# A change to a kernel

A Trainium2 kernel in raw Bass for eight cores. Each change is traced through the code before it is run; then its result is given, and at the end why.

## The reference

~~~python
import jax, jax.numpy as jnp
from jax import lax
import numpy as np
D_MODEL = 1024
BATCH = 32
SEQ = 2048
DEPTH = 2
N_Q_HEADS = 8
N_KV_HEADS = 2
HEAD_DIM = 64
WINDOW = 128
ATTN_BLOCK = 128
ATTN_WIDTH = N_Q_HEADS * HEAD_DIM
KV_WIDTH = N_KV_HEADS * HEAD_DIM
CONV_WIDTH = D_MODEL - ATTN_WIDTH
CONV_KERNEL = 31
IN0_WIDTH = ATTN_WIDTH + 2 * KV_WIDTH + 2 * CONV_WIDTH
POOL_WINDOWS = (2, 4, 8, 16)
POOL_WIDTH = D_MODEL // 2
POOL_GROUP = POOL_WIDTH // len(POOL_WINDOWS)
SGU_WIDTH = D_MODEL - POOL_WIDTH
SGU_HEADS = 4
SGU_HEAD_DIM = SGU_WIDTH // SGU_HEADS
SGU_CHUNK = 128
IN1_WIDTH = POOL_WIDTH + 2 * SGU_WIDTH
D_FF = -(-(8 * D_MODEL) // (3 * 256)) * 256
N_EVEN = (DEPTH + 1) // 2
N_ODD = DEPTH // 2
EPS = 1e-5
kernel_name = "hybrid_swa_conformer_pool_sgu"
def rms_norm(x, g):
    xf = x.astype(jnp.float32)
    y = xf * lax.rsqrt(jnp.mean(xf * xf, axis=-1, keepdims=True) + EPS)
    return (y * g.astype(jnp.float32)).astype(x.dtype)
def layer_norm(x, g, b):
    xf = x.astype(jnp.float32)
    mu = jnp.mean(xf, axis=-1, keepdims=True)
    var = jnp.mean(jnp.square(xf - mu), axis=-1, keepdims=True)
    y = (xf - mu) * lax.rsqrt(var + EPS)
    return (y * g.astype(jnp.float32) + b.astype(jnp.float32)).astype(x.dtype)
def sliding_window_attention(q, k, v, sinks):
    B, S = q.shape[0], q.shape[1]
    nb = S // ATTN_BLOCK
    G = N_Q_HEADS // N_KV_HEADS
    qb = q.reshape(B, nb, ATTN_BLOCK, N_KV_HEADS, G, HEAD_DIM)
    kb = k.reshape(B, nb, ATTN_BLOCK, N_KV_HEADS, HEAD_DIM)
    vb = v.reshape(B, nb, ATTN_BLOCK, N_KV_HEADS, HEAD_DIM)
    def with_prev(t):
        prev = jnp.pad(t, ((0, 0), (1, 0), (0, 0), (0, 0), (0, 0)))[:, :-1]
        return jnp.concatenate([prev, t], axis=2)
    kw, vw = with_prev(kb), with_prev(vb)
    logits = jnp.einsum('bnqkgd,bnskd->bnkgqs', qb, kw).astype(jnp.float32) * (HEAD_DIM ** -0.5)
    qi = jnp.arange(ATTN_BLOCK)[:, None]
    r = jnp.arange(2 * ATTN_BLOCK)[None, :]
    dist = qi + ATTN_BLOCK - r
    band = (dist >= 0) & (dist < WINDOW)
    key_pos = jnp.arange(nb)[:, None, None] * ATTN_BLOCK + r[None] - ATTN_BLOCK
    mask = band[None] & (key_pos >= 0)
    logits = jnp.where(mask[None, :, None, None], logits, -jnp.inf)
    sink = sinks.astype(jnp.float32).reshape(1, 1, N_KV_HEADS, G, 1, 1)
    m = jnp.maximum(jnp.max(logits, axis=-1, keepdims=True), sink)
    p = jnp.exp(logits - m)
    probs = p / (jnp.sum(p, axis=-1, keepdims=True) + jnp.exp(sink - m))
    out = jnp.einsum('bnkgqs,bnskd->bnqkgd', probs.astype(v.dtype), vw)
    return out.reshape(B, S, ATTN_WIDTH)
def conformer_conv(c, conv_w, conv_b, ln_g, ln_b):
    a, gate = jnp.split(c, 2, axis=-1)
    h = a * jax.nn.sigmoid(gate)
    h = lax.conv_general_dilated(
        h, conv_w[:, None, :].astype(h.dtype), window_strides=(1,),
        padding=[(CONV_KERNEL - 1, 0)],
        dimension_numbers=('NWC', 'WIO', 'NWC'),
        feature_group_count=CONV_WIDTH) + conv_b
    h = layer_norm(h, ln_g, ln_b)
    return jax.nn.silu(h)
def multiscale_pool(z, w_pool, scale):
    S = z.shape[1]
    zf = z.astype(jnp.float32)
    cs = jnp.cumsum(zf, axis=1)
    t = jnp.arange(S)
    outs = []
    for g, w in enumerate(POOL_WINDOWS):
        lo, hi = g * POOL_GROUP, (g + 1) * POOL_GROUP
        c = cs[..., lo:hi]
        prev = jnp.pad(c, ((0, 0), (w, 0), (0, 0)))[:, :S]
        cnt = jnp.minimum(t + 1, w).astype(jnp.float32)[:, None]
        pooled = (c - prev) / cnt - zf[..., lo:hi]
        outs.append(jnp.einsum('bsc,cd->bsd', pooled.astype(z.dtype), w_pool[g]))
    return jnp.concatenate(outs, axis=-1) * scale
def chunked_spatial_gating(z, ln_g, ln_b, w_s, b_s):
    B, S = z.shape[0], z.shape[1]
    u, v = jnp.split(jax.nn.gelu(z), 2, axis=-1)
    v = layer_norm(v, ln_g, ln_b)
    nc = S // SGU_CHUNK
    vc = v.reshape(B, nc, SGU_CHUNK, SGU_HEADS, SGU_HEAD_DIM)
    causal = jnp.tril(jnp.ones((SGU_CHUNK, SGU_CHUNK), dtype=bool))
    w = jnp.where(causal[None], w_s, jnp.zeros_like(w_s))
    mixed = jnp.einsum('gts,bcsgh->bctgh', w, vc) + b_s.T[None, None, :, :, None]
    return u * mixed.reshape(B, S, SGU_WIDTH)
def swiglu(h, w_gate, w_up, w_down):
    return (jax.nn.silu(h @ w_gate) * (h @ w_up)) @ w_down
def setup_inputs(seed: int = 0) -> dict:
    key = jax.random.key(seed)
    ks = jax.random.split(key, 24)
    f32 = jnp.float32
    def nrm(k, shape, s):
        return jax.random.normal(k, shape, f32) * s
    def gain(k, shape):
        return 1.0 + 0.02 * jax.random.normal(k, shape, f32)
    return {
        'x': jax.random.normal(ks[0], (BATCH, SEQ, D_MODEL), f32),
        'mix_norm': gain(ks[1], (DEPTH, D_MODEL)),
        'a_w_in': nrm(ks[2], (N_EVEN, D_MODEL, IN0_WIDTH), D_MODEL ** -0.5),
        'a_b_in': nrm(ks[3], (N_EVEN, IN0_WIDTH), 0.02),
        'a_sinks': nrm(ks[4], (N_EVEN, N_Q_HEADS), 1.0),
        'a_conv_w': nrm(ks[5], (N_EVEN, CONV_KERNEL, CONV_WIDTH), CONV_KERNEL ** -0.5),
        'a_conv_b': nrm(ks[6], (N_EVEN, CONV_WIDTH), 0.02),
        'a_cln_g': gain(ks[7], (N_EVEN, CONV_WIDTH)),
        'a_cln_b': nrm(ks[8], (N_EVEN, CONV_WIDTH), 0.02),
        'a_w_out': nrm(ks[9], (N_EVEN, D_MODEL, D_MODEL), D_MODEL ** -0.5),
        'c_w_in': nrm(ks[10], (N_ODD, D_MODEL, IN1_WIDTH), D_MODEL ** -0.5),
        'c_w_pool': nrm(ks[11], (N_ODD, len(POOL_WINDOWS), POOL_GROUP, POOL_GROUP), POOL_GROUP ** -0.5),
        'c_pool_scale': gain(ks[12], (N_ODD, POOL_WIDTH)),
        'c_sln_g': gain(ks[13], (N_ODD, SGU_WIDTH)),
        'c_sln_b': nrm(ks[14], (N_ODD, SGU_WIDTH), 0.02),
        'c_w_s': nrm(ks[15], (N_ODD, SGU_HEADS, SGU_CHUNK, SGU_CHUNK), SGU_CHUNK ** -0.5),
        'c_b_s': gain(ks[16], (N_ODD, SGU_HEADS, SGU_CHUNK)),
        'c_w_out': nrm(ks[17], (N_ODD, D_MODEL, D_MODEL), D_MODEL ** -0.5),
        'ffn_norm': gain(ks[18], (DEPTH, D_MODEL)),
        'ffn_w_gate': nrm(ks[19], (DEPTH, D_MODEL, D_FF), D_MODEL ** -0.5),
        'ffn_w_up': nrm(ks[20], (DEPTH, D_MODEL, D_FF), D_MODEL ** -0.5),
        'ffn_w_down': nrm(ks[21], (DEPTH, D_FF, D_MODEL), D_FF ** -0.5),
        'final_norm': gain(ks[22], (D_MODEL,)),
    }
def reference(x, mix_norm, a_w_in, a_b_in, a_sinks, a_conv_w, a_conv_b, a_cln_g, a_cln_b, a_w_out,
              c_w_in, c_w_pool, c_pool_scale, c_sln_g, c_sln_b, c_w_s, c_b_s, c_w_out,
              ffn_norm, ffn_w_gate, ffn_w_up, ffn_w_down, final_norm):
    B, S = x.shape[0], x.shape[1]
    h = x
    for i in range(DEPTH):
        j = i // 2
        hn = rms_norm(h, mix_norm[i])
        if i % 2 == 0:
            z = hn @ a_w_in[j] + a_b_in[j]
            q = z[..., :ATTN_WIDTH].reshape(B, S, N_Q_HEADS, HEAD_DIM)
            k = z[..., ATTN_WIDTH:ATTN_WIDTH + KV_WIDTH].reshape(B, S, N_KV_HEADS, HEAD_DIM)
            v = z[..., ATTN_WIDTH + KV_WIDTH:ATTN_WIDTH + 2 * KV_WIDTH].reshape(B, S, N_KV_HEADS, HEAD_DIM)
            c = z[..., ATTN_WIDTH + 2 * KV_WIDTH:]
            attn = sliding_window_attention(q, k, v, a_sinks[j])
            conv = conformer_conv(c, a_conv_w[j], a_conv_b[j], a_cln_g[j], a_cln_b[j])
            h = h + jnp.concatenate([attn, conv], axis=-1) @ a_w_out[j]
        else:
            z = hn @ c_w_in[j]
            pool = multiscale_pool(z[..., :POOL_WIDTH], c_w_pool[j], c_pool_scale[j])
            sgu = chunked_spatial_gating(z[..., POOL_WIDTH:], c_sln_g[j], c_sln_b[j], c_w_s[j], c_b_s[j])
            h = h + jnp.concatenate([pool, sgu], axis=-1) @ c_w_out[j]
        h = h + swiglu(rms_norm(h, ffn_norm[i]), ffn_w_gate[i], ffn_w_up[i], ffn_w_down[i])
    return rms_norm(h, final_norm)
~~~

## The kernel

This version passes the check below. Parts that the changes do not touch are left out, as marked.

~~~python
import numpy as np
import concourse.bass as bass
import concourse.mybir as mybir
from concourse.bass_utils import run_bass_kernel_spmd
F32 = mybir.dt.float32
BF = mybir.dt.bfloat16
AF = mybir.ActivationFunctionType
ALU = mybir.AluOpType
AX = mybir.AxisListType
NCORES = 8
D = 1024
KD = 8
NF = 22
ST = 512
NB = 4
EPS = 1e-5
# ... lines 17 to 43 stand in the diff
    __slots__ = ("id", "stream", "emit", "deps", "sig", "cnt", "dma", "dsem", "dval", "tag", "cost", "lat", "succ",
                 "nrem", "ready", "fin", "table", "prio")
class Prog:
    STREAMS = ("pe", "act", "dve", "pool", "sp")
# ... lines 48 to 60 left out
    def _rng(ap):
# ... lines 62 to 81 left out
        S = a = L = 0
        free = [(abs(stp), cnt) for (stp, cnt) in dims[1:] if cnt > 1 and stp != 0]
# ... lines 84 to 121 left out
    def flush(self):
        buf = self.pebuf
        if not buf:
            return
        self.pebuf = []
        reads, writes, seen = [], [], set()
        for it, rd, w, c in buf:
            for lst, a in [(reads, x) for x in rd] + [(writes, w)]:
                r = self._rng(a)
                k = (lst is writes, r)
                if k not in seen:
                    seen.add(k)
                    lst.append(r)
        def emit(e, buf=buf):
            first = None
            ins = None
            for it, rd, w, c in buf:
                ins = it(e)
            return ins
        self.add("pe", emit, rr=reads, ww=writes, cost=sum(c for _, _, _, c in buf))
    def add(self, stream, emit, reads=(), writes=(), dma=False, is_out=False, cost=0.1, lat=0.0, table=None, rr=None,
# ... lines 143 to 152 left out
        op.dma = dma
# ... lines 154 to 157 left out
        op.cost = cost
# ... lines 159 to 190 left out
    def schedule(self):
# ... lines 192 to 200 left out
        free = {s: 0.0 for s in self.STREAMS}
# ... lines 202 to 264 left out
    def emit_all(self, block, sems, dsems):
# ... lines 266 to 282 left out
        def run_stream(s, eng):
            seen = {}
            for op in self.streams[s]:
# ... lines 286 to 298 left out
                for key, val in waits.items():
# ... lines 300 to 303 left out
                    eng.wait_ge(sem, val)
# ... lines 305 to 310 left out
            if s == "sp":
# ... lines 312 to 315 left out
                for (st_, di), val in fin.items():
                    eng.wait_ge(dsems[st_][di], val)
        @block.tensor
        def _(e):
            run_stream("pe", e)
        @block.scalar
        def _(e):
            run_stream("act", e)
        @block.vector
        def _(e):
            run_stream("dve", e)
        @block.gpsimd
        def _(e):
            run_stream("pool", e)
        @block.sync
        def _(e):
            run_stream("sp", e)
        self.nwaits = nwaits
def perm_q():
    idx = np.zeros(512, dtype=np.int64)
    for c in range(4):
        for half in range(2):
            for d in range(64):
                idx[c * 128 + half * 64 + d] = (half * 4 + c) * 64 + d
# ... lines 340 to 349 stand in the diff
    cst[:, K_IDENT:K_IDENT + 128] = np.eye(128, dtype=np.float32)
    qi = np.arange(128)[:, None]
    r = np.arange(256)[None, :]
    dist = qi + 128 - r
    band = (dist >= 0) & (dist < 128)
    NEG = -30000.0
    cst[:, K_MASK:K_MASK + 256] = np.where(band, 0.0, NEG)
    first = band & (r >= 128)
    cst[:, K_MASK + 256:K_MASK + 512] = np.where(first, 0.0, NEG)
    s = np.arange(128)[:, None]
    t = np.arange(128)[None, :]
    cst[:, K_TRIL:K_TRIL + 128] = (s <= t).astype(np.float32)
    for g, w in enumerate((2, 4, 8, 16)):
        cur = np.where((t - s >= 0) & (t - s < w), 1.0 / w, 0.0) - (s == t)
        prev = np.where((t + 128 - s) < w, 1.0 / w, 0.0)
        cnt = np.minimum(t + 1, w).astype(np.float64)
        fst = np.where((t - s >= 0) & (t - s < w), 1.0 / cnt, 0.0) - (s == t)
        cst[:, K_POOL + g * 128:K_POOL + (g + 1) * 128] = cur
        cst[:, K_POOL + (4 + g) * 128:K_POOL + (5 + g) * 128] = prev
# ... lines 369 to 375 stand in the diff
    return out
DNF = ((0, 8), (8, 16), (16, 22))
def slab_width(key):
# ... lines 379 to 393 stand in the diff
            blk = rows(a_w_out[:, j * 512:(j + 1) * 512])
        elif nm == "in1":
            c0 = (0, 1024, 512)[j]
            blk = rows(c_w_in[:, c0:c0 + 512])
        elif nm == "out1":
            blk = rows(c_w_out[:, j * 512:(j + 1) * 512])
        elif nm[:2] == "gu":
            l = int(nm[2])
            blk = np.concatenate([rows(wg[l][:, j * 256:(j + 1) * 256]),
                                  rows(wu[l][:, j * 256:(j + 1) * 256])], axis=2)
        else:
            l = int(nm[2])
            half, part = divmod(j, 3)
            lo, hi = DNF[part]
            blk = rows(wd[l][lo * 128:hi * 128, half * 512:(half + 1) * 512])
        n = slab_width((nm, j))
        wsrc[i, :, :n] = blk.reshape(128, n)
    return wsrc
def prep_inputs(inp, ncores, nseq):
    f = lambda a: np.ascontiguousarray(np.asarray(a, dtype=np.float32))
    x = f(inp["x"])
    pin = perm_in0()
    pq = perm_q()
    a_w_in = f(inp["a_w_in"])[0][:, pin]
    a_b_in = f(inp["a_b_in"])[0][pin]
    a_w_out = f(inp["a_w_out"])[0]
    a_w_out = np.concatenate([a_w_out[pq], a_w_out[512:]], axis=0)
    cols = np.zeros((128, NCOL), dtype=np.float32)
    colv = lambda v: np.asarray(v, dtype=np.float32).reshape(-1, 128).T
    cols[:, C_GMIX0:C_GMIX0 + 8] = colv(inp["mix_norm"][0])
    cols[:, C_GMIX1:C_GMIX1 + 8] = colv(inp["mix_norm"][1])
    cols[:, C_GFFN0:C_GFFN0 + 8] = colv(inp["ffn_norm"][0])
# ... lines 426 to 433 stand in the diff
    cols[:, C_SINK:C_SINK + 8] = np.broadcast_to(f(inp["a_sinks"])[0][None, :], (128, 8))
    cols[:, C_SLNG:C_SLNG + 4] = colv(inp["c_sln_g"][0])
# ... lines 436 to 447 stand in the diff
    maps = []
    for c in range(ncores):
        m = dict(shared)
        m["x"] = np.ascontiguousarray(x[c * nseq:(c + 1) * nseq])
        maps.append(m)
    return maps
def build(nseq, seqlen, dbg=None):
    pg = Prog()
    nc = pg.nc
    nst_seq = seqlen // ST
# ... lines 458 to 460 left out
    dram_in = lambda name, shape: nc.dram_tensor(name, shape, F32, kind="ExternalInput").ap()
    x = dram_in("x", [nseq, seqlen, D])
    wsrc = dram_in("wsrc", [len(keys), 128, SLAB])
    cols_d = dram_in("cols", [128, NCOL])
    rows_d = dram_in("rows", [1, 512])
    bc_d = dram_in("bc", [128, NBC])
# ... lines 467 to 470 left out
    wscr = nc.dram_tensor("wscr", [len(keys), 128, SLAB], BF).ap()
    import contextlib
    es = contextlib.ExitStack()
    with es:
# ... lines 475 to 484 stand in the diff
        poolm = sb("poolm", [128, 12, 128], BF)
        wpool_b = sb("wpool_b", [128, 4, 128], BF)
        wst_b = sb("wst_b", [128, 4, 128], BF)
        col_eps = sb("col_eps", [128, 1], F32)
        col_mh = sb("col_mh", [128, 1], F32)
# ... lines 490 to 496 stand in the diff
        hnT_F = sb("hnTF", [128, NB, KD, 128], BF)
        hnT_M = sb("hnTM", [128, NB, KD, 128], BF)
        hnrow = [sb("hnr%d" % i, [128, D], BF) for i in range(2)]
        sqjF = sb("sqj", [128, 512], BF)
        actb = sb("actb", [128, NF, ST], BF)
# ... lines 502 to 508 stand in the diff
        arena = sb("arena", [128, 8 * 1024], BF)
        psum = es.enter_context(nc.psum_tensor("psum", [128, 8, 512], F32))
        sems = {s: es.enter_context(nc.semaphore("sem_" + s)) for s in Prog.STREAMS}
        dsems = {s: [es.enter_context(nc.semaphore("dsem_%s%d" % (s, i))) for i in range(NDS[s])]
                 for s in ("sp", "pool", "act")}
        block = es.enter_context(nc.Block())
        KB = 1024
        def view(t, off_b, nelem, dt):
            o = off_b // 2
            n = nelem * _esize(dt) // 2
            v = t[:, o:o + n]
            return v if dt == BF else v.bitcast(dt)
        hm_flat = hnT_M[:].rearrange("p b k t -> p (b k t)")
        ab_flat = actb[:].rearrange("p f t -> p (f t)")
        Sm = view(arena, 0, 1024, F32).rearrange("p (g s) -> p g s", s=256)
        sqjM = view(arena, 15 * KB, 512, BF)
        gl_th = view(arena, 0, 512, F32)
# ... lines 526 to 535 stand in the diff
        sgt = [view(arena, 12 * KB + i * 2 * KB, 512, F32) for i in range(2)]
        uT = catB
        cstg = view(ab_flat, 0, 1536, F32)
        wsf = view(ab_flat, 8 * KB, 512, F32).rearrange("p (g t) -> p g t", t=128)
        wpf = view(ab_flat, 10 * KB, 512, F32).rearrange("p (g t) -> p g t", t=128)
        slnb = view(ab_flat, 12 * KB, 512, F32)
# ... lines 542 to 548 stand in the diff
            for stp, c in ap.ap[1:]:
                n *= c
            return n
        def insb(ap):
            return "PSUM" not in str(ap.space).upper()
        def mm(o, lhsT, rhs, start, stop):
            n = fsz(o)
            c = max(n, 64) / 2400.0 + 0.003
            if lhsT.dtype == F32:
                c *= 4
            pg.pe(lambda e: e.matmul(o, lhsT=lhsT, rhs=rhs, start=start, stop=stop), [lhsT, rhs], o, c)
        def tr(o, in_, idn):
            pg.pe(lambda e: e.transpose(o, in_, idn), [in_, idn], o, 0.057)
        TABS = {"Tanh": ("exp", "silu", "gelu"), "Exp": ("exp",), "Silu": ("silu",), "Gelu_apprx_tanh": ("gelu",),
                "Sqrt": ("sqrt",)}
        def act(o, in_, func, bias=None, scale=None, accum=None):
            kw = {}
            rd = [in_]
            if bias is not None:
                kw["bias"] = bias
                if not isinstance(bias, float):
                    rd.append(bias)
            if scale is not None:
                kw["scale"] = scale
                if not isinstance(scale, float):
                    rd.append(scale)
            wr = [o]
            c = 0.17 + fsz(o) * 0.00083
            if accum is not None:
                kw["accum_out"] = accum
                wr.append(accum)
                c += 0.1
            tab = TABS.get(str(func).split(".")[-1], "any")
            pg.add("act", lambda e: e.activation(out=o, in_=in_, func=func, **kw), reads=rd, writes=wr, cost=c,
                   table=tab)
# ... lines 584 to 589 left out
        def tt(o, a, b, op, eng="dve"):
            c = vcost(o, [a, b], o.dtype == BF and a.dtype == BF and b.dtype == BF)
            if eng == "pool":
                c = 0.15 + fsz(o) * 0.0022
            pg.add(eng, lambda e: e.tensor_tensor(out=o, in0=a, in1=b, op=op), reads=[a, b], writes=[o], cost=c)
        def ts(o, a, s1, op0, s2=None, op1=None, eng="dve"):
            rd = [a]
            if not isinstance(s1, float):
                rd.append(s1)
            if s2 is not None and not isinstance(s2, float):
                rd.append(s2)
            c = vcost(o, [a], True)
            if eng == "pool":
                c = 0.08 + fsz(o) * 0.0023
            if op1 is None:
                pg.add(eng, lambda e: e.tensor_scalar(out=o, in0=a, scalar1=s1, scalar2=None, op0=op0),
                       reads=rd, writes=[o], cost=c)
            else:
                pg.add(eng, lambda e: e.tensor_scalar(out=o, in0=a, scalar1=s1, scalar2=s2, op0=op0, op1=op1),
                       reads=rd, writes=[o], cost=c)
        def stt(o, a, s, b, op0, op1):
            rd = [a, b]
            if not isinstance(s, float):
                rd.append(s)
            pg.add("dve", lambda e: e.scalar_tensor_tensor(out=o, in0=a, scalar=s, in1=b, op0=op0, op1=op1),
                   reads=rd, writes=[o], cost=vcost(o, [a, b], False))
        def cp(o, a, eng="dve"):
            if eng == "act":
                pg.add("act", lambda e: e.activation(out=o, in_=a, func=AF.Copy), reads=[a], writes=[o],
                       cost=0.17 + fsz(o) * 0.00083, table="any")
            else:
                c = vcost(o, [a], True) if eng == "dve" else 0.15 + fsz(o) * 0.0015
                pg.add(eng, lambda e: e.tensor_copy(out=o, in_=a), reads=[a], writes=[o], cost=c)
        def memset(o, val, eng="dve"):
            pg.add(eng, lambda e: e.memset(o, val), reads=[], writes=[o], cost=0.1 + fsz(o) * 0.0005)
        def recip(o, a):
            pg.add("dve", lambda e: e.reciprocal(out=o, in_=a), reads=[a], writes=[o], cost=0.15 + fsz(o) * 0.0064)
        def reduce_max(o, a):
            pg.add("dve", lambda e: e.tensor_reduce(out=o, in_=a, axis=AX.X, op=ALU.max), reads=[a], writes=[o],
                   cost=0.15 + fsz(a) * 0.00104)
        def dma(o, in_, q="sp", rd_track=True, is_out=False, kind="ld"):
            reads = [in_] if rd_track else []
            n = 4 if o.dtype == F32 else 2
            for stp, c in o.ap:
                n *= c
            rate = 0.085e6 if kind == "cast" else 0.29e6
            pg.add(q, lambda e: e.dma_start(out=o, in_=in_), reads=reads, writes=[o], dma=True, is_out=is_out,
                   cost=n / rate, lat=2.5)
        def col(c):
            return cols[:, c:c + 1]
        bank = lambda b: psum[:, b, :]
        bankb = lambda b: psum[:, b, :].bitcast(BF)
# ... lines 642 to 657 left out
        class Ring:
# ... lines 659 to 665 left out
            def fill(self):
# ... lines 667 to 674 left out
            def take(self, key):
                q = self.used
                assert self.seq[q] == key, (self.seq[q], key)
                assert q < self.loaded
                self.used = q + 1
                return self.buf[:, q % self.slots, :]
            def free(self):
                self.freed += 1
                self.fill()
        rF = Ring(ringF, RF)
        rM = Ring(ringM, RM)
        dma(cols[:], cols_d, rd_track=False)
        dma(cstg[:, 0:768], cst_d[:, 0:768], rd_track=False)
        for b_ in range(NB):
            dma(h[0][:, b_, :], x[0, b_ * 128:(b_ + 1) * 128, :], rd_track=False)
        dma(wsf, wst_d, rd_track=False)
# ... lines 691 to 696 stand in the diff
        cp(identb[:], cstg[:, K_IDENT:K_IDENT + 128])
# ... lines 698 to 704 stand in the diff
        memset(kT[:, 0:128], 0.0)
        memset(vtok[:, 0, :], 0.0)
# ... lines 707 to 713 stand in the diff
        cp(wpool_b[:], wpf)
        cp(poolm[:], cstg[:].rearrange("p (m t) -> p m t", t=128))
        bk0 = mbank()
        for g in range(4):
            o_ = psum[:, bk0, g * 128:(g + 1) * 128]
            mm(o_, slnb[:, g * 128:(g + 1) * 128], wsf[:, g, :], True, False)
            mm(o_, onef, rowf[:, g * 128:(g + 1) * 128], False, True)
        cp(sgb[:], bank(bk0).rearrange("p (g t) -> p g t", t=128))
        pg.flush()
        pg.frozen = set(FROZEN)
# ... lines 724 to 735 left out
        def pow_rstd(stg, b):
            pg.add("pool", lambda e, o=rstd(stg, b): e.tensor_tensor(out=o, in0=o, in1=col_mh[:], op=ALU.pow),
                   reads=[rstd(stg, b), col_mh[:]], writes=[rstd(stg, b)], cost=0.5)
# ... lines 739 to 750 left out
        def n_tr(stg, b, gcol, dst):
            bk = mbank()
            pv = bankb(bk).rearrange("p (k t) -> p k t", t=128)
# ... lines 754 to 757 left out
        MM = 216
# ... lines 759 to 766 left out
        def out_items(hh, lhs, nm, stg, gcol, dst):
            it = []
            box = {}
            def grp(half, b):
# ... lines 771 to 774 left out
                for k in range(KD):
                    mm(bank(bk), lhs(k, b), w[:, k, :], k == 0, k == KD - 1)
                resid(hh, b, half, bk, stg, False)
                if b == NB - 1:
                    rM.free()
            for half in range(2):
                for b in range(NB):
                    it.append((lambda half=half, b=b: grp(half, b), 8 * MM, 1500))
                    if half == 1 and b == 2:
                        it.append((lambda: n_scale(hh, stg, 0), 0, 0))
                    if half == 1 and b == 3:
                        it.append((lambda: n_scale(hh, stg, 1), 0, 500))
                        it.append((lambda: n_tr(stg, 0, gcol, dst), 2 * MM, 500))
            it.append((lambda: (n_scale(hh, stg, 2), n_tr(stg, 1, gcol, dst)), 2 * MM, 1500))
# ... lines 789 to 803 stand in the diff
            hh = h[ti % 3]
            hT = hnT_M
            it = []
            def stats(b):
                act(hnrow[b % 2][:], hh[:, b, :], AF.Square, scale=1.0 / 32.0, accum=ss(S_A, 0, b))
                ts(rstd(S_A, b), ss(S_A, 0, b), EPS, ALU.add)
# ... lines 810 to 820 stand in the diff
            it += norm_items(hh, S_A, C_GMIX0, hT)
            box = {}
            def take(j):
                wid = 512 if j < 3 else 256
                box["w"] = rM.take(("in0", j))[:, 0:8 * wid].rearrange("p (k c) -> p k c", c=wid)
            def chan(bk, c0):
                w = box["w"]
                for k in range(KD):
                    mm(bank(bk).rearrange("p (b t) -> p b t", t=128), w[:, k, c0:c0 + 128], hT[:, :, k, :],
# ... lines 830 to 846 stand in the diff
                for b in range(NB):
                    for k in range(KD):
# ... lines 849 to 900 stand in the diff
                mi = 1 if (first and b == 0) else 0
                mk = mask2[:, mi:mi + 1, :].broadcast_to([128, 4, 256])
                for g in range(4):
                    mm(S4[:, g, :], catA[ph:ph + 64, b, g, :], kT[ph:ph + 64, b * 128:b * 128 + 256], True, True)
                tt(Sm[:, :, :], S4[:, :, :], mk, ALU.add)
                so = small[:, p % 2, :]
                reduce_max(so[:, 0:4], Sm[:, :, :])
                stt(so[:, 4:8], so[:, 0:4], -0.125, nsink[:, kv * 4:kv * 4 + 4], ALU.mult, ALU.min)
                tt(so[:, 8:12], cols[:, C_SINK + kv * 4:C_SINK + kv * 4 + 4], so[:, 4:8], ALU.add)
            def att_E(p):
                so = small[:, p % 2, :]
                for g in range(4):
                    act(Sm[:, g, :], Sm[:, g, :], AF.Exp, bias=so[:, 4 + g:5 + g], scale=0.125,
# ... lines 914 to 917 left out
                for g in range(4):
                    ts(Pn[:, g, :], Sm[:, g, :], so[:, 20 + g:21 + g], ALU.mult)
            def att_T(p):
                PTp = bankb(B_T).rearrange("p (a g q) -> p a g q", g=4, q=128)
                for a in range(2):
                    for g in range(4):
                        tr(PTp[:, a, g, :], Pn[:, g, a * 128:(a + 1) * 128], identb[:])
                cp(PT[:], bankb(B_T).rearrange("p (a c) -> p a c", c=512), eng="act")
            def att_PV(p):
                b, kv = divmod(p, 2)
                ph = kv * 64
                for a in range(2):
                    mm(psum[ph:ph + 64, B_O, :], vtok[:, b + a, ph:ph + 64], PT[:, a, :], a == 0, a == 1)
                if kv == 1:
# ... lines 932 to 953 stand in the diff
            it += out_items(hh, lhs, "out0", S_F0, C_GFFN0, hnT_F)
            return it
        def C_items(ti):
# ... lines 957 to 962 left out
            def take(j):
                box["w"] = rM.take(("in1", j)).rearrange("p (k c) -> p k c", c=512)
            def tok(bk, b):
                for k in range(KD):
                    mm(bank(bk), hT[:, b, k, :], box["w"][:, k, :], k == 0, k == KD - 1)
# ... lines 968 to 976 left out
            def v_(b):
# ... lines 978 to 980 left out
                st6 = vsm[:, b, 0:6]
                mv = vsm[:, b, 6:8]
                sd = vsm[:, b, 8:9]
# ... lines 984 to 987 left out
                pg.add("pool", lambda e: e.tensor_tensor(out=sd, in0=sd, in1=col_mh[:], op=ALU.pow),
                       reads=[sd, col_mh[:]], writes=[sd], cost=0.5)
# ... lines 990 to 1048 left out
        def F_items(ti, l):
# ... lines 1050 to 1087 left out
            for f in range(NF):
                it.append((lambda f=f: g_(f), 8 * MM, 0))
                it.append((lambda f=f: u_(f), 8 * MM, 0))
            for half in range(2):
                for b in range(NB):
                    for part in range(2):
                        it.append((lambda half=half, b=b, part=part: d_(half, b, part), 11 * MM, 0))
            return it
        def fin_items(ti):
            hh = h[ti % 3]
            s_, st_ = divmod(ti, nst_seq)
            def fin(b):
                stt(hh[:, b, :], hh[:, b, :], rstd(S_FIN, b), gfin[:], ALU.mult, ALU.mult)
                t0 = st_ * ST + b * 128
                dma(out[s_, t0:t0 + 128, :], hh[:, b, :], q="sp", is_out=True)
            return [(lambda b=b: fin(b)) for b in range(NB)]
# ... lines 1104 to 1110 stand in the diff
            phases.append(((t_, 0), ("C", t_ - 1), t_ + 1 if t_ + 1 >= 3 else None))
            phases.append(((t_ - 1, 1), ("A", t_ + 1) if t_ + 1 < ntiles else ("C", t_), None))
        if ntiles == 1:
            phases.append((None, ("C", 0), None))
        phases.append(((ntiles - 1, 1), None, None))
        rM.seq += seqA
        for f_, m_, _ in phases:
            if f_:
                rF.seq += seqF(f_[1])
            if m_:
                rM.seq += seqA if m_[0] == "A" else seqC
        rM.fill()
# ... lines 1123 to 1143 left out
        pg.emit_all(block, sems, dsems)
    return nc, pg
_CACHE = {}
def kernel(**inputs):
    xs = np.asarray(inputs["x"])
    B, S, _ = xs.shape
# ... lines 1150 to 1157 left out
    return np.concatenate(outs, axis=0).astype(np.float32)
~~~

## The check

Each version is built for the chip and then run in the instruction-level simulator with its race detector on. The run must end, and the outputs must be finite and agree with the reference within bounds. A version can fail by a data race, a semaphore race, a deadlock, NaN or inf, wrong values, a read of memory that it has not written, or a refusal by the build. The simulator fills memory that was never written with NaN and refuses most reads of bytes that still belong to an earlier tile. The race detector takes semaphore waits and drains, with what follows from them, as order. Queue order serves between TensorE's matmuls and transposes, except in the row-tile case below; on another engine it does not order a compute instruction's write after an earlier compute instruction's read, whatever the distance. It also counts as data races, when nothing orders them, two engines on one PSUM bank and 32-partition quadrant, reads included; two matmuls from different row tiles of one tiling mode into one bank and quadrant; and two Pool instructions in which different Q7 cores both read or both write the same 16 partitions, the cores being counted from each operand's start partition. A wait on an engine's compute instruction covers its earlier compute instructions. Most reads of SBUF or PSUM bytes last written under another tensor's name are refused, padding included.

## Change 1, to the kernel above

~~~diff
--- before.py
+++ after.py
@@ -17,27 +17,27 @@
 SLAB = 4096
 RF = 5
 RM = 2
-NDIAG = 32
+NPH = 4
+NMO = 9
+NCG = 16
 LOOK = 0
 PE_MARGIN = 0.8
 NDS = {"sp": 12, "act": 4, "pool": 48}
 C_GMIX0, C_GMIX1, C_GFFN0, C_GFFN1 = 0, 8, 16, 24
 C_BIN = 32
-C_CONVW = 46
-C_CONVB = 170
-C_CLNG = 174
-C_CLNB = 178
-C_PSCALE = 182
-C_SINK = 186
-C_SLNG = 194
-NCOL = 198
+C_CLNG = 46
+C_CLNB = 50
+C_PSCALE = 54
+C_SINK = 58
+C_SLNG = 66
+NCOL = 70
 K_IDENT = 0
 K_MASK = 128
 K_TRIL = 640
 K_POOL = 768
 NCST = 768 + 1536
-B_SLNB, B_BV, B_GFIN = 0, 512, 640
-NBC = 1664
+B_SLNB, B_BV, B_GFIN, B_CONVB = 0, 512, 640, 1664
+NBC = 2176
 def _esize(dt):
     return 2 if dt == BF else 4
 class Op:
@@ -340,10 +340,11 @@
     return idx
 def perm_in0():
     pq = perm_q()
-    cols = list(pq) + list(range(512, 768))
+    cols = []
     for cc in range(4):
         cols += list(range(768 + cc * 128, 768 + (cc + 1) * 128))
         cols += list(range(1280 + cc * 128, 1280 + (cc + 1) * 128))
+    cols += list(pq) + list(range(512, 768))
     return np.array(cols, dtype=np.int64)
 def host_consts():
     cst = np.zeros((128, NCST), dtype=np.float32)
@@ -369,7 +370,7 @@
         cst[:, K_POOL + (8 + g) * 128:K_POOL + (9 + g) * 128] = fst
     return cst
 def slab_list():
-    out = [("in0", j) for j in range(4)] + [("out0", j) for j in range(2)]
+    out = [("in0", j) for j in range(4)] + [("cv", j) for j in range(5)] + [("out0", j) for j in range(2)]
     out += [("gu0", j) for j in range(11)] + [("dn0", j) for j in range(6)]
     out += [("in1", j) for j in range(3)] + [("out1", j) for j in range(2)]
     out += [("gu1", j) for j in range(11)] + [("dn1", j) for j in range(6)]
@@ -379,15 +380,33 @@
     nm, j = key
     if nm == "in0" and j == 3:
         return 8 * 256
+    if nm == "cv":
+        return min(32, NCG * NMO - 32 * j) * 128
     if nm.startswith("dn"):
         lo, hi = DNF[j % 3]
         return (hi - lo) * 512
     return SLAB
-def pack_slabs(a_w_in, a_w_out, c_w_in, c_w_out, wg, wu, wd):
+def conv_blocks(cw):
+    tp = np.zeros((128, NCG * NMO, 128), dtype=np.float32)
+    c = np.arange(32)
+    for cg in range(NCG):
+        for m in range(NMO):
+            for q in range(NPH):
+                for p in range(NPH):
+                    j = NPH * m + q - p - 2
+                    if 0 <= j <= 30:
+                        tp[q * 32 + c, cg * NMO + m, p * 32 + c] = cw[j, cg * 32:cg * 32 + 32]
+    return tp.reshape(128, -1)
+def pack_slabs(cw, a_w_in, a_w_out, c_w_in, c_w_out, wg, wu, wd):
     keys = slab_list()
     wsrc = np.zeros((len(keys), 128, SLAB), dtype=np.float32)
     rows = lambda w: w.reshape(-1, 128, w.shape[1]).transpose(1, 0, 2)
+    cvm = conv_blocks(cw)
     for i, (nm, j) in enumerate(keys):
+        if nm == "cv":
+            n = slab_width((nm, j))
+            wsrc[i, :, :n] = cvm[:, j * SLAB:j * SLAB + n]
+            continue
         if nm == "in0":
             blk = rows(a_w_in[:, j * 512:min((j + 1) * 512, 1792)])
         elif nm == "out0":
@@ -426,8 +445,6 @@
     cols[:, C_GFFN1:C_GFFN1 + 8] = colv(inp["ffn_norm"][1])
     cols[:, C_BIN:C_BIN + 14] = colv(a_b_in)
     cw = f(inp["a_conv_w"])[0]
-    cols[:, C_CONVW:C_CONVW + 124] = cw.T.reshape(4, 128, 31).transpose(1, 0, 2).reshape(128, 124)
-    cols[:, C_CONVB:C_CONVB + 4] = colv(inp["a_conv_b"][0])
     cols[:, C_CLNG:C_CLNG + 4] = colv(inp["a_cln_g"][0])
     cols[:, C_CLNB:C_CLNB + 4] = colv(inp["a_cln_b"][0])
     cols[:, C_PSCALE:C_PSCALE + 4] = colv(inp["c_pool_scale"][0])
@@ -436,12 +453,13 @@
     rows = f(inp["c_b_s"])[0].reshape(1, 512)
     bc = np.zeros((128, NBC), dtype=np.float32)
     bc[:, B_SLNB:B_SLNB + 512] = np.broadcast_to(f(inp["c_sln_b"])[0][None, :], (128, 512))
-    bc[:, B_BV:B_BV + 128] = np.broadcast_to(a_b_in[640:768][None, :], (128, 128))
+    bc[:, B_BV:B_BV + 128] = np.broadcast_to(a_b_in[1664:1792][None, :], (128, 128))
+    bc[:, B_CONVB:B_CONVB + 512] = np.broadcast_to(f(inp["a_conv_b"])[0][None, :], (128, 512))
     bc[:, B_GFIN:B_GFIN + 1024] = np.broadcast_to(f(inp["final_norm"])[None, :], (128, 1024))
     wpool = np.ascontiguousarray(f(inp["c_w_pool"])[0].transpose(1, 0, 2))
     wst = np.ascontiguousarray(f(inp["c_w_s"])[0].transpose(2, 0, 1))
     shared = {
-        "wsrc": pack_slabs(a_w_in, a_w_out, f(inp["c_w_in"])[0], f(inp["c_w_out"])[0],
+        "wsrc": pack_slabs(f(inp["a_conv_w"])[0], a_w_in, a_w_out, f(inp["c_w_in"])[0], f(inp["c_w_out"])[0],
                            f(inp["ffn_w_gate"]), f(inp["ffn_w_up"]), f(inp["ffn_w_down"])),
         "cols": cols, "rows": rows, "bc": bc, "wpool": wpool, "wst": wst, "cst": host_consts(),
     }
@@ -475,10 +493,10 @@
         sb = lambda name, shape, dt: es.enter_context(nc.sbuf_tensor(name, shape, dt))
         cols = sb("cols_s", [128, NCOL], F32)
         nsink = sb("nsink", [128, 8], F32)
-        hbg = sb("hbg", [128, 4], F32)
+        hbg = sb("hbg", [128, 8], F32)
         identb = sb("identb", [128, 128], BF)
         mask2 = sb("mask2", [128, 2, 256], BF)
-        onesm_b = sb("onesm_b", [128, 128], BF)
+        convb = sb("convb", [128, 512], F32)
         bvb = sb("bvb", [128, 128], F32)
         gfin = sb("gfin", [128, 1024], F32)
         sgb = sb("sgb", [128, 4, 128], F32)
@@ -490,7 +508,6 @@
         stat = sb("stat", [128, 6, 16], F32)
         small = sb("small", [128, 2, 32], F32)
         vsm = sb("vsm", [128, 4, 16], F32)
-        diagbuf = sb("diagbuf", [128, NDIAG, 128], BF)
         ringF = sb("ringF", [128, RF, SLAB], BF)
         ringM = sb("ringM", [128, RM, SLAB], BF)
         h = [sb("h%d" % i, [128, NB, D], F32) for i in range(3)]
@@ -502,7 +519,8 @@
         th = [sb("th%d" % i, [128, ST], F32) for i in range(2)]
         kT = sb("kT", [128, 128 + ST], BF)
         vtok = sb("vtok", [128, 1 + NB, 128], BF)
-        glu = sb("glu", [128, 4, 30 + ST], BF)
+        G = sb("G", [128, NCG, 8 + 128], BF)
+        csm = sb("csm", [128, 48], F32)
         zprev = sb("zprev", [128, 512], BF)
         catA = sb("catA", [128, NB, 4, 128], BF)
         catB = sb("catB", [128, 4, ST], BF)
@@ -526,10 +544,9 @@
         gl_a = view(arena, 2 * KB, 512, F32)
         Pn = view(arena, 4 * KB, 1024, BF).rearrange("p (g s) -> p g s", s=256)
         PT = view(arena, 6 * KB, 1024, BF).rearrange("p (a c) -> p a c", c=512)
-        cv = view(arena, 8 * KB, 2048, F32).rearrange("p (c t) -> p c t", t=ST)
-        cvb = view(hm_flat, 0, 2048, BF).rearrange("p (c t) -> p c t", t=ST)
-        cvq = view(hm_flat, 4 * KB, 2048, BF).rearrange("p (c t) -> p c t", t=ST)
-        rst = view(hm_flat, 0, 512, F32)
+        gluS = view(arena, 4 * KB, 2048, BF).rearrange("p (c q n) -> p c q n", q=NPH, n=128)
+        cvt = view(arena, 8 * KB, 2048, F32).rearrange("p (q c) -> p q c", c=512)
+        cvn = view(hm_flat, 0, 2048, BF).rearrange("p (q c) -> p q c", c=512)
         ztok = view(arena, 0, 2048, BF).rearrange("p (b c) -> p b c", c=512)
         vg = [view(arena, 4 * KB + i * 2 * KB, 512, F32) for i in range(2)]
         vln = view(arena, 8 * KB, 2048, BF).rearrange("p (b c) -> p b c", c=512)
@@ -542,7 +559,7 @@
         rowf = view(ab_flat, 14 * KB, 512, F32)[0:1, :]
         onef = view(ab_flat, 16 * KB, 128, F32)[0:1, :]
         trilf = view(ab_flat, 17 * KB, 128, F32)
-        FROZEN = ("cols_s", "nsink", "hbg", "identb", "mask2", "onesm_b", "bvb", "gfin", "sgb", "poolm", "wpool_b",
+        FROZEN = ("cols_s", "nsink", "hbg", "identb", "mask2", "convb", "bvb", "gfin", "sgb", "poolm", "wpool_b",
                   "wst_b", "col_eps", "col_mh", "wscr")
         def fsz(ap):
             n = 1
@@ -691,6 +708,7 @@
         dma(wpf, wpool_d, rd_track=False)
         dma(slnb, bc_d[:, B_SLNB:B_SLNB + 512], rd_track=False)
         dma(bvb[:], bc_d[:, B_BV:B_BV + 128], rd_track=False)
+        dma(convb[:], bc_d[:, B_CONVB:B_CONVB + 512], rd_track=False)
         dma(gfin[:], bc_d[:, B_GFIN:B_GFIN + 1024], rd_track=False)
         dma(rowf, rows_d, rd_track=False)
         conv_to(len(keys))
@@ -698,7 +716,6 @@
         cp(mask2[:], cstg[:, K_MASK:K_MASK + 512].rearrange("p (a s) -> p a s", s=256))
         cp(trilf, cstg[:, K_TRIL:K_TRIL + 128])
         dma(cstg[:], cst_d[:, K_POOL:K_POOL + 1536], rd_track=False)
-        memset(onesm_b[:], 1.0 / 512.0)
         memset(onef, 1.0)
         memset(col_eps[:], EPS)
         memset(col_mh[:], -0.5)
@@ -707,7 +724,8 @@
         memset(zprev[:], 0.0)
         ts(nsink[:], cols[:, C_SINK:C_SINK + 8], -1.0, ALU.mult)
         for cc in range(4):
-            ts(hbg[:, cc:cc + 1], col(C_BIN + 7 + 2 * cc), 0.5, ALU.mult)
+            ts(hbg[:, cc:cc + 1], col(C_BIN + 2 * cc), 0.5, ALU.mult)
+            ts(hbg[:, 4 + cc:5 + cc], col(C_BIN + 1 + 2 * cc), 0.5, ALU.mult)
         for g in range(4):
             tt(wsf[:, g, :], wsf[:, g, :], trilf, ALU.mult)
         cp(wst_b[:], wsf)
@@ -789,15 +807,6 @@
             it.append((lambda: (n_scale(hh, stg, 3), n_tr(stg, 2, gcol, dst)), 2 * MM, 2500))
             it.append((lambda: n_tr(stg, 3, gcol, dst), 2 * MM, 1500))
             return it
-        dstate = {"i": 0}
-        def gen_diag(cc):
-            slots = []
-            for j in range(31):
-                dslot = dstate["i"] % NDIAG
-                dstate["i"] += 1
-                ts(diagbuf[:, dslot, :], identb[:], col(C_CONVW + cc * 31 + j), ALU.mult, 0.5, ALU.mult, eng="pool")
-                slots.append(dslot)
-            return slots
         def A_items(ti):
             s_, st_ = divmod(ti, nst_seq)
             first = st_ == 0
@@ -810,11 +819,11 @@
                 pow_rstd(S_A, b)
             def start():
                 if first:
-                    memset(glu[:, :, 0:30], 0.0)
+                    memset(G[:, :, 0:8], 0.0)
                 else:
                     cp(kT[:, 0:128], kT[:, ST:ST + 128], eng="pool")
                     cp(vtok[:, 0, :], vtok[:, NB, :], eng="pool")
-                    cp(glu[:, :, 0:30], glu[:, :, ST:ST + 30], eng="pool")
+                    cp(G[:, :, 0:8], G[:, :, 128:136], eng="pool")
                 for b in range(NB):
                     stats(b)
             it.append((start, 0, 4000))
@@ -830,17 +839,18 @@
                        k == 0, k == KD - 1)
             def q_(c):
                 if c == 0:
-                    take(0)
+                    take(2)
                 bk = mbank()
                 chan(bk, c * 128)
-                act(catA[:, :, c, :], bank(bk).rearrange("p (b t) -> p b t", t=128), AF.Identity, bias=col(C_BIN + c))
+                act(catA[:, :, c, :], bank(bk).rearrange("p (b t) -> p b t", t=128), AF.Identity,
+                    bias=col(C_BIN + 8 + c))
                 if c == 3:
                     rM.free()
-                    take(1)
+                    take(3)
             def k_():
                 bk = mbank()
                 chan(bk, 0)
-                act(kT[:, 128:128 + ST], bank(bk), AF.Identity, bias=col(C_BIN + 4))
+                act(kT[:, 128:128 + ST], bank(bk), AF.Identity, bias=col(C_BIN + 12))
             def v_():
                 bk = mbank()
                 w = box["w"]
@@ -849,52 +859,77 @@
                         mm(psum[:, bk, b * 128:(b + 1) * 128], hT[:, b, k, :], w[:, k, 128:256], k == 0, k == KD - 1)
                 tt(vtok[:, 1:1 + NB, :], bank(bk).rearrange("p (b c) -> p b c", c=128),
                    bvb[:].unsqueeze(1).broadcast_to([128, NB, 128]), ALU.add)
+                pg.flush()
+                rM.free()
             def ga(cc):
+                if cc in (0, 2):
+                    take(cc // 2)
                 bk = mbank()
-                chan(bk, {0: 256, 1: 0, 2: 256, 3: 0}[cc])
-                act(gl_a, bank(bk), AF.Identity, bias=col(C_BIN + 6 + 2 * cc))
+                chan(bk, (cc % 2) * 256)
+                act(gl_a, bank(bk), AF.Identity, bias=hbg[:, cc:cc + 1], scale=0.5)
             def gg(cc):
                 bk = mbank()
-                chan(bk, {0: 384, 1: 128, 2: 384, 3: 128}[cc])
-                act(gl_th, bank(bk), AF.Tanh, bias=hbg[:, cc:cc + 1], scale=0.5)
-                stt(glu[:, cc, 30:30 + ST], gl_th, 1.0, gl_a, ALU.add, ALU.mult)
-                if cc in (0, 2):
+                chan(bk, (cc % 2) * 256 + 128)
+                act(gl_th, bank(bk), AF.Tanh, bias=hbg[:, 4 + cc:5 + cc], scale=0.5)
+                stt(gluS[:, cc, :, :].rearrange("p q n -> p n q"), gl_th.rearrange("p (n q) -> p n q", q=NPH), 1.0,
+                    gl_a.rearrange("p (n q) -> p n q", q=NPH), ALU.add, ALU.mult)
+                if cc in (1, 3):
                     rM.free()
-                    take(2 if cc == 0 else 3)
                 if cc == 3:
-                    rM.free()
+                    for q in range(NPH):
+                        for i in range(4):
+                            dma(G[q * 32:q * 32 + 32, i::4, 8:136], gluS[i * 32:i * 32 + 32, :, q, :])
+            for cc in range(4):
+                it.append((lambda cc=cc: ga(cc), 8 * MM, 800))
+                it.append((lambda cc=cc: gg(cc), 8 * MM, 800))
             for c in range(4):
                 it.append((lambda c=c: q_(c), 8 * MM, 800))
             it.append((k_, 8 * MM, 800))
             it.append((v_, 9 * MM, 800))
-            for cc in range(4):
-                it.append((lambda cc=cc: ga(cc), 8 * MM, 800))
-                it.append((lambda cc=cc: gg(cc), 8 * MM, 800))
             S4 = psum[:, 3:5, :].rearrange("p a (g s) -> p (a g) s", s=256)
             B_T, B_O, B_CV = 5, 6, 7
-            dsl = {}
-            def conv(cc, part):
-                if part == 0:
-                    dsl[cc] = gen_diag(cc)
-                for j in (range(0, 16) if part == 0 else range(16, 31)):
-                    mm(bank(B_CV), diagbuf[:, dsl[cc][j], :], glu[:, cc, j:j + ST], j == 0, j == 30)
-                if part == 1:
-                    act(cv[:, cc, :], bank(B_CV), AF.Identity, bias=col(C_CONVB + cc))
-                    act(cvb[:, cc, :], bank(B_CV), AF.Identity, bias=col(C_CONVB + cc))
-                    act(cvq[:, cc, :], bank(B_CV), AF.Square, bias=col(C_CONVB + cc))
+            cbox = {}
+            def conv(cc):
+                for i in range(4):
+                    for m in range(NMO):
+                        n = (cc * 4 + i) * NMO + m
+                        if n % 32 == 0:
+                            cbox["w"] = rM.take(("cv", n // 32))
+                        mm(psum[:, B_CV, i * 128:(i + 1) * 128], G[:, cc * 4 + i, m:m + 128],
+                           cbox["w"][:, (n % 32) * 128:(n % 32) * 128 + 128], m == 0, m == NMO - 1)
+                        if n % 32 == 31 or n == NCG * NMO - 1:
+                            rM.free()
+                ov = cvt[:, :, cc * 128:(cc + 1) * 128].rearrange("n q (i c) -> n i q c", c=32)
+                bv = convb[:, cc * 128:(cc + 1) * 128].rearrange("n (i c) -> n i c", c=32)
+                tt(ov, bank(B_CV).rearrange("n (i q c) -> n i q c", q=NPH, c=32),
+                   bv.unsqueeze(2).broadcast_to([128, 4, NPH, 32]), ALU.add)
             def ln1():
-                for cc in range(4):
-                    mm(bank(B_CV), onesm_b[:], cvb[:, cc, :], cc == 0, cc == 3)
-                for cc in range(4):
-                    mm(bank(B_T), onesm_b[:], cvq[:, cc, :], cc == 0, cc == 3)
-                act(rst, bank(B_CV), AF.Square)
-                tt(rst, bank(B_T), rst, ALU.subtract)
-                act(rst, rst, AF.Sqrt, bias=col_eps[:], scale=1.0)
-                recip(rst, rst)
-            def ln2(cc):
-                tt(cv[:, cc, :], cv[:, cc, :], bank(B_CV), ALU.subtract)
-                stt(cv[:, cc, :], cv[:, cc, :], col(C_CLNG + cc), rst, ALU.mult, ALU.mult)
-                act(catB[:, cc, :], cv[:, cc, :], AF.Silu, bias=col(C_CLNB + cc))
+                for q in range(NPH):
+                    st6 = csm[:, q * 6:q * 6 + 6]
+                    mv = csm[:, 24 + q * 2:26 + q * 2]
+                    cq = cvt[:, q, :]
+                    pg.add("dve", lambda e, st6=st6, cq=cq: e.bn_stats(out=st6, in_=cq), reads=[cq], writes=[st6],
+                           cost=0.68)
+                    pg.add("dve", lambda e, st6=st6, mv=mv: e.bn_aggr(out=mv, in_=st6), reads=[st6], writes=[mv],
+                           cost=0.17)
+                    sd = csm[:, 32 + q:33 + q]
+                    ts(sd, mv[:, 1:2], EPS, ALU.add)
+                    pg.add("pool", lambda e, sd=sd: e.tensor_tensor(out=sd, in0=sd, in1=col_mh[:], op=ALU.pow),
+                           reads=[sd, col_mh[:]], writes=[sd], cost=0.5)
+            def ln2(q):
+                ts(cvn[:, q, :], cvt[:, q, :], csm[:, 24 + 2 * q:25 + 2 * q], ALU.subtract, csm[:, 32 + q:33 + q],
+                   ALU.mult)
+            def ln3(hf):
+                bk = (B_CV, B_T)[hf]
+                pv = bankb(bk).rearrange("p (c q n) -> p c q n", q=NPH, n=128)
+                for c in range(2):
+                    for q in range(NPH):
+                        cc = hf * 2 + c
+                        tr(pv[:, c, q, :], cvn[:, q, cc * 128:(cc + 1) * 128], identb[:])
+                for c in range(2):
+                    cc = hf * 2 + c
+                    act(catB[:, cc, :].rearrange("p (n q) -> p q n", q=NPH), pv[:, c, :, :], AF.Silu,
+                        bias=col(C_CLNB + cc), scale=col(C_CLNG + cc))
             def att_S(p):
                 b, kv = divmod(p, 2)
                 ph = kv * 64
@@ -932,22 +967,22 @@
                     cp(catA[:, b, :, :], bank(B_O).rearrange("p (g q) -> p g q", q=128), eng="act")
             fill = []
             for cc in range(4):
-                fill += [(lambda cc=cc: conv(cc, 0), 16 * MM, 600), (lambda cc=cc: conv(cc, 1), 15 * MM, 600)]
-            fill.append((ln1, 8 * MM, 6000))
-            for cc in range(4):
-                fill.append((lambda cc=cc: ln2(cc), 0, 1000))
+                fill.append((lambda cc=cc: conv(cc), 16 * MM, 600))
+            fill.append((ln1, 0, 6000))
+            for q in range(NPH):
+                fill.append((lambda q=q: ln2(q), 0, 1000))
+            for hf in range(2):
+                fill.append((lambda hf=hf: ln3(hf), 0, 1000))
             NP = 2 * NB
             it.append((lambda: att_S(0), 2 * MM, 1500))
             for p in range(NP):
-                for _ in range(2):
-                    if fill:
+                for _ in range(1 if p < 4 else 2):
+                    if fill and p > 0:
                         it.append(fill.pop(0))
                 it.append((lambda p=p: att_E(p), 0, 3500))
                 it.append((lambda p=p: att_T(p), 2 * MM, 0))
                 if p + 1 < NP:
                     it.append((lambda p=p: att_S(p + 1), 2 * MM, 1500))
-                if fill and p >= 4:
-                    it.append(fill.pop(0))
                 it.append((lambda p=p: att_PV(p), 2 * MM, 500))
             it += fill
             lhs = lambda k, b: catA[:, b, k, :] if k < 4 else catB[:, k - 4, b * 128:(b + 1) * 128]
@@ -1104,7 +1139,7 @@
         for t_ in range(1, ntiles):
             pass
         seqF = lambda l: [("gu%d" % l, j) for j in range(11)] + [("dn%d" % l, j) for j in range(6)]
-        seqA = [("in0", j) for j in range(4)] + [("out0", j) for j in range(2)]
+        seqA = [("in0", j) for j in range(4)] + [("cv", j) for j in range(5)] + [("out0", j) for j in range(2)]
         seqC = [("in1", j) for j in range(3)] + [("out1", j) for j in range(2)]
         phases = [((0, 0), ("A", 1) if ntiles > 1 else None, None)]
         for t_ in range(1, ntiles):
~~~

### Trace

1. Hunks in order.
- Constants: `NPH = 4`, `NMO = 9`, `NCG = 16` replace `NDIAG`. Columns shrink to 70, and `NBC` becomes 2176.
- `perm_in0` puts the conv columns first. `slab_list` and `seqA` gain five `cv` slabs. `conv_blocks` and `pack_slabs` build them.
- `hbg` grows to 8 columns and `convb` replaces `onesm_b`. `diagbuf` and `glu` go; `G` and `csm` come.
- Views: `gluS` at arena 4-8 KB, `cvt` at 8-16 KB, `cvn` in `hm_flat` 0-4 KB.
- `start` carries `G[:, :, 0:8]`. The projections are reordered, and `gg` ends with 16 DMAs.
- `conv`, `ln1`, `ln2` and `ln3` are new, on banks 7 and 5. The filler order changes.

2. Column layout. C_BIN takes 32..45, CLNG 46..49, CLNB 50..53, PSCALE 54..57, SINK 58..65, SLNG 66..69, which makes 70. In `bc`, 1664 + 512 = 2176. `gfin` keeps 640..1663. Nothing overlaps.

3. Projection permutation. Columns 0..1023 are a and gate for cc 0..3 in 128-wide pairs, 1024..1535 are q, and 1536..1791 are k and v.
- Slab 0 holds a0, g0, a1, g1, so `chan(bk, (cc % 2) * 256)` and `+ 128` with `take(cc // 2)` hit the right columns.
- Slab 2 is q and slab 3 is k at 0 and v at 128.
- Bias blocks are 2cc, 2cc+1, 8+c and 12, with v at 13, which is `a_b_in[1664:1792]`. All agree.

4. Is the factor 0.5, once in the diagonals, lost? `gl_a` is now `scale=0.5` with bias `hbg[:, cc]`, half the a bias. `gl_th` is tanh of half the gate. (th+1)·a/2 equals a·sigmoid(gate), so the half has moved into `gl_a`.

5. Phase layout. `gluS[:, cc, q, n]` receives time 4n+q. The DMA writes `G[q*32:q*32+32, i::4, 8:136]` from `gluS[i*32:i*32+32, :, q, :]`, both [32, 4, 128]. G index i+4cc is therefore channel group 4cc+i. For i=3, the indices are 3, 7, 11, 15. The four q and four i cover every partition and group, so columns 8..135 are fully written.

6. Conv arithmetic. Output row n and phase p means t = 4n+p. Operand column n+m holds time 4(n+m-8)+q. The tap must satisfy t-30+j = that time, so j = 4m+q-p-2, exactly the host formula.
- At m=0 only (q,p) = (2,0), (3,0), (3,1) give j = 0, 1, 0.
- At m=8, j = 30+q-p, valid for q ≤ p.
- Every j from 0 to 30 is reached for each p, so nine offsets suffice.
- The assignment uses two length-32 index arrays around an integer and fills one diagonal from `cw[j, ...]`, of matching length.

7. History. `start` copies 128..135, the last eight n of the previous tile, to 0..7, or clears them for a new sequence. That is 32 time steps and the formula needs 30. The zero weights multiply finite values. The copy's order against the earlier matmuls and the later DMAs rests on the `Prog` tracker, since all go through `pg.add` with these operands.

8. Slab arithmetic. 16·9 = 144 blocks, 32 to a slab, makes four full slabs and one of 16 blocks, 2048 columns. `slab_width(("cv",4))` gives 2048. n=143 reads columns 1920..2047 of its slab, inside the loaded part.

9. Ring order. The takes are in0 0, 1, 2, 3, then cv 0..4, then out0. The frees come at gg(1), gg(3), q_(3), `v_`, then n=31, 63, 95, 127, 143. Each take has one free, and never more than one slab is held. With two slots the next key can be loaded, and `seqA` has the same sequence.

10. Does a free inside `conv` precede the registration of its matmuls? At n=31 the last `mm` may still sit in `pebuf` when `rM.free()` calls `fill`. The refill DMA goes through `pg.add`, whose opening lines are left out. Psum consumers such as the `act` in `k_` come right after buffered matmuls without an explicit flush, so `add` must register the buffer in at least that case. Whether it does so for a DMA is not printed. This stays the weakest place.

11. Would such a split damage accumulation? Splits fall at groups 3 (m=4), 7 (m=0), 10 (m=5) and 14 (m=1). Both halves write the same columns of bank 7, so they are ordered. Groups in the bank run one after another, and each completes before the next `start`. PSUM page: `first_mm` clears bits, not data, so finished columns survive.

12. Evacuation. PSUM columns are i·128+p·32+c. `ov` maps them to phase, channel cc·128+i·32+c, and `bv` broadcasts over phase. There are three free dims per operand, one PSUM input and an SBUF output, which is legal for VectorE. The next `conv` writes the columns this `tt` reads, a tracked reuse.

13. Norm. `bn_stats` takes 512 fp32 channels of one phase, with time on partitions, so it averages over channels as the reference does. csm slots are 0..23, 24..31 and 32..35, below 48. EPS is added and then raised to -0.5. `ln2` uses two fp32 [P,1] scalars, the same dtype, as the Trainium skill's VectorE page requires.

14. `ln3`. Each bank receives 2·4·128 bf16, exactly 2 KB, with even aligned runs, so transposed pairs land in place. Output is channel by n. `act` writes catB at 4n+q with gain as scale and bias from CLNB. `lhs` later reads 128 consecutive times. The order holds.

15. Aliases. `gluS` is overwritten later by Pn and PT, while 16 DMAs read it. The DMAs have `rd_track` left true, so these reads are registered. `cvn` overwrites hnT_M after q, k and v read it, all registered. The tracker's treatment of `i::4` and of permuted dims (32, 512, 1) is in left-out lines.

16. Filler. p=1..3 emit conv 0..2, p=4 conv 3 and `ln1`, p=5 and 6 the four `ln2`, p=7 both `ln3`. Everything precedes `out_items`. `ln3(1)` uses bank 5 between PT copies, each ordered by access to that bank.

17. Space and leftovers. Removed per partition are 8192, 256, 4336 and 512 bytes. Added are 2048, 16, 4352 and 192, so the total shrinks. `convb` is loaded before the freeze. No printed use of a removed name remains.

18. Weighing. Index maths, biases, slabs, capacity and operand rules close. The riskiest new access is the ring refill after the mid-group `rM.free()`, carried by `pg.add`, with the DMAs from `gluS` into `G` next, closed by `reads = [in_] if rd_track else []`. No fault is shown by the printed lines. The forecast is a pass, with a data race the likeliest alternative.

Verdict before the run: it passes the check (chance of passing: 80 in 100).

### Result

The version passed the check.

## Why change 1 passed

A near version gave wrong values:

~~~text
output 0 (32, 2048, 1024): relative error 2.218e-02 (under 2e-2 is asked for); farthest at (8, 1176, 134): -0.19295638799667358 for -0.0649561956524849
~~~

From that version to this one:

~~~diff
--- before.py
+++ after.py
@@ -454,5 +454,5 @@
     bc = np.zeros((128, NBC), dtype=np.float32)
     bc[:, B_SLNB:B_SLNB + 512] = np.broadcast_to(f(inp["c_sln_b"])[0][None, :], (128, 512))
-    bc[:, B_BV:B_BV + 128] = np.broadcast_to(a_b_in[640:768][None, :], (128, 128))
+    bc[:, B_BV:B_BV + 128] = np.broadcast_to(a_b_in[1664:1792][None, :], (128, 128))
     bc[:, B_CONVB:B_CONVB + 512] = np.broadcast_to(f(inp["a_conv_b"])[0][None, :], (128, 512))
     bc[:, B_GFIN:B_GFIN + 1024] = np.broadcast_to(f(inp["final_norm"])[None, :], (128, 1024))
~~~

The change moves the conv columns to the front of `perm_in0`, so every bias taken by position must move too. The permuted `a_b_in` has 14 blocks of 128: eight alternating a and gate blocks (0 to 1023), four q blocks (1024 to 1535), k (1536 to 1663) and v (1664 to 1791). The v bias does not come through `C_BIN`. It is cut out separately as `a_b_in[1664:1792]` and added by the `tt` into `vtok`. The weight side agrees: slab 3 starts at column 1536, and `v_` reads `w[:, k, 128:256]`, which is 1664 to 1791.

The near version differs only in `a_b_in[640:768]`. Before the change that was v, after 512 q and 128 k columns. Now it is block 5, the gate bias of cc 2. Both bias sets are drawn at scale 0.02, so the output stays finite and nothing in the order of instructions changes. The message fits: wrong values, relative error 2.218e-02, just over the 2e-2 asked for. The rule that decides the case comes from the code: a bias slice must use the same permuted columns as its weights. The Trainium skill does not bear on it.

The trace in hindsight. The forecast was right. Step 3 decided it: it placed v at block 13 and matched `a_b_in[1664:1792]`, exactly the line in which the near version fails. The tap formula, the 144 blocks, the split positions (m = 4, 0, 5, 1) and the filler order recount correctly. Steps 7, 10 and 15 rested on left-out lines: the tracker's handling of the history copy, of the refill after `rM.free()` inside `conv`, and of `i::4` and the permuted views. The pass settles these for the check, with no race reported; it proves nothing about the chip.

To carry over. When a change permutes the columns of a packed weight, recompute every hard-coded slice of the matching bias, including copies kept apart from the main bias table. A stale slice of small values can give finite output only slightly out of bounds, as here.
